# A change to a kernel

A Trainium2 kernel in Tile. Each change is traced through the code before it is run; then its result is given, and at the end why.

## The inputs

From the reference program:

~~~python
D_MODEL = 1024
BATCH = 1
SEQ = 512
DEPTH = 2
GRID_W = 64
N_MIXERS = 4
GROUP_WIDTH = D_MODEL // N_MIXERS
HEAD_DIM = 64
Q_BLOCK = 128
EPS = 1e-6
NA_HEADS = GROUP_WIDTH // HEAD_DIM
NA_WIN_ROWS = 8
NA_WIN_COLS = 16
DIFF_HEADS = GROUP_WIDTH // HEAD_DIM
DIFF_QK_DIM = HEAD_DIM // 2
DIFF_V_DIM = HEAD_DIM
GQA_HEADS = GROUP_WIDTH // HEAD_DIM
GQA_KV_HEADS = GQA_HEADS // 2
ROPE_THETA = 10000.0
MLA_HEADS = GROUP_WIDTH // HEAD_DIM
MLA_Q_LORA = GROUP_WIDTH
MLA_KV_LORA = GROUP_WIDTH // 2
MLA_NOPE_DIM = HEAD_DIM
MLA_ROPE_DIM = HEAD_DIM // 2
MLA_V_DIM = HEAD_DIM
D_FF = -(-8 * D_MODEL // (3 * 256)) * 256
IN_SIZES = (
    NA_HEADS * HEAD_DIM, NA_HEADS * HEAD_DIM, NA_HEADS * HEAD_DIM,
    DIFF_HEADS * 2 * DIFF_QK_DIM, DIFF_HEADS * 2 * DIFF_QK_DIM, DIFF_HEADS * DIFF_V_DIM,
    GQA_HEADS * HEAD_DIM, GQA_KV_HEADS * HEAD_DIM, GQA_KV_HEADS * HEAD_DIM,
    MLA_Q_LORA, MLA_KV_LORA, MLA_ROPE_DIM,
)
IN_WIDTH = sum(IN_SIZES)
def setup_inputs(seed: int = 0) -> dict:
    key = jax.random.key(seed)
    ks = jax.random.split(key, 21)
    def normal(k, shape, scale):
        return scale * jax.random.normal(k, shape, jnp.float32)
    def gain(k, shape):
        return 1.0 + normal(k, shape, 0.05)
    return {
        "x": normal(ks[0], (BATCH, SEQ, D_MODEL), 1.0),
        "pre_mix_norm": gain(ks[1], (DEPTH, D_MODEL)),
        "w_in": normal(ks[2], (DEPTH, D_MODEL, IN_WIDTH), D_MODEL ** -0.5),
        "na_rel_bias": normal(ks[3], (DEPTH, NA_HEADS, 2 * NA_WIN_ROWS - 1, 2 * NA_WIN_COLS - 1), 0.1),
        "diff_lambda_q1": normal(ks[4], (DEPTH, DIFF_QK_DIM), 0.1),
        "diff_lambda_k1": normal(ks[5], (DEPTH, DIFF_QK_DIM), 0.1),
        "diff_lambda_q2": normal(ks[6], (DEPTH, DIFF_QK_DIM), 0.1),
        "diff_lambda_k2": normal(ks[7], (DEPTH, DIFF_QK_DIM), 0.1),
        "diff_subln": gain(ks[8], (DEPTH, DIFF_V_DIM)),
        "gqa_q_norm": gain(ks[9], (DEPTH, HEAD_DIM)),
        "gqa_k_norm": gain(ks[10], (DEPTH, HEAD_DIM)),
        "mla_q_norm": gain(ks[11], (DEPTH, MLA_Q_LORA)),
        "mla_kv_norm": gain(ks[12], (DEPTH, MLA_KV_LORA)),
        "mla_w_uq": normal(ks[13], (DEPTH, MLA_Q_LORA, MLA_HEADS * (MLA_NOPE_DIM + MLA_ROPE_DIM)), MLA_Q_LORA ** -0.5),
        "mla_w_ukv": normal(ks[14], (DEPTH, MLA_KV_LORA, MLA_HEADS * (MLA_NOPE_DIM + MLA_V_DIM)), MLA_KV_LORA ** -0.5),
        "w_o": normal(ks[15], (DEPTH, MIX_WIDTH, D_MODEL), MIX_WIDTH ** -0.5),
        "post_mix_norm": gain(ks[16], (DEPTH, D_MODEL)),
        "pre_ffn_norm": gain(ks[17], (DEPTH, D_MODEL)),
        "ffn_w_gate_up": normal(ks[18], (DEPTH, D_MODEL, 2 * D_FF), D_MODEL ** -0.5),
        "ffn_w_down": normal(ks[19], (DEPTH, D_FF, D_MODEL), D_FF ** -0.5),
        "post_ffn_norm": gain(ks[20], (DEPTH, D_MODEL)),
    }
def setup_inputs(seed=0):
    import zlib
    import numpy as np
    out = dict(_drawn_inputs(seed))
    spreads = {}
    factors = {'na_rel_bias': 3.024,
     'diff_lambda_q2': 15.057,
     'gqa_q_norm': 8.0,
     'gqa_k_norm': 8.0,
     'mla_q_norm': 7.344,
     'mla_kv_norm': 4.343,
     'diff_lambda_q1': 2.822}
    for name, (base, spread) in spreads.items():
        noise = np.random.default_rng([zlib.crc32(name.encode()), seed]).standard_normal(out[name].shape)
        drawn = base * np.exp(spread * noise) if base else spread * noise
        out[name] = __import__('jax').numpy.asarray(drawn.astype(out[name].dtype))
    for name, factor in factors.items():
        out[name] = (out[name] * factor).astype(out[name].dtype)
    return out
~~~

## The kernel

This version passes the check below. Parts that the changes do not touch are left out, as marked.

~~~python
import math
from contextlib import ExitStack
import concourse.bass as bass
import concourse.tile as tile
from concourse import mybir
from concourse.masks import make_identity
from concourse._compat import with_exitstack
F32 = mybir.dt.float32
F32R = mybir.dt.float32r
AF = mybir.ActivationFunctionType
ALU = mybir.AluOpType
AX = mybir.AxisListType
P = 128
S = 512
D = 1024
DEPTH = 2
EPS = 1e-6
NT = S // P
ND = D // P
NF = 2816 // P
CH = 1024
ATTN_SCALE = 64 ** -0.5
DIFF_SCALE = 32 ** -0.5
MLA_SCALE = 96 ** -0.5
NA_K0 = (0, 64, 192, 256)
@with_exitstack
def encoder_kernel(
    ctx: ExitStack,
    tc: tile.TileContext,
    x, win_f, win_v, win_g, win_m, wuq, wukv, wo, wgu, wdn, nrm, natab, alibi,
    gqw, mlw, subw, lamv, cosg, sing, cosk, sink, cosq, sinq, out,
):
    nc = tc.nc
    V, A, G, PE, SP = nc.vector, nc.scalar, nc.gpsimd, nc.tensor, nc.sync
    const = ctx.enter_context(tc.tile_pool(name="const", bufs=1))
    wp = ctx.enter_context(tc.tile_pool(name="wp", bufs=1))
    gp = ctx.enter_context(tc.tile_pool(name="gp", bufs=1))
    sm = ctx.enter_context(tc.tile_pool(name="sm", bufs=1))
    ps = ctx.enter_context(tc.tile_pool(name="ps", bufs=1, space=bass.MemoryType.PSUM))
    PSB = {"mm": 3, "sc": 2, "tp": 2, "av": 1}
    def bank(tag):
        return ps.tile([P, 512], F32, name=f"ps_{tag}", tag=tag, bufs=PSB[tag])
    def small(n, tag, bufs=8):
        return sm.tile([P, n], F32, name=tag, tag=tag, bufs=bufs)
    ident = const.tile([P, P], F32, name="ident")
    make_identity(nc, ident)
    mhalf = const.tile([P, 8], F32, name="mhalf")
    V.memset(mhalf, -0.5)
    bones = const.tile([P, 2], F32, name="bones")
# ... lines 50 to 52 left out
    cosg_t = const.tile([P, NT, 64], F32, name="cosg_t")
    sing_t = const.tile([P, NT, 64], F32, name="sing_t")
    cosk_t = const.tile([P, NT, 32], F32, name="cosk_t")
    sink_t = const.tile([P, NT, 32], F32, name="sink_t")
    xs = gp.tile([P, NT, D], F32, name="xs")
    def load_norm(l, j, w):
        SP.dma_start(w, nrm[l, j])
        return w
    wcnt = [0]
    def load_w(src, n, lo_eng="v"):
        raw = wp.tile([P, CH], F32, name="raw", tag="raw", bufs=2)
        hi = wp.tile([P, CH], F32R, name="whi", tag="whi", bufs=4)
        lo = wp.tile([P, CH], F32R, name="wlo", tag="wlo", bufs=4)
        SP.dma_start(raw[:, :n], src)
        A.activation(hi[:, :n], raw[:, :n], AF.Copy)
        e = G if lo_eng == "g" else V
        e.tensor_tensor(lo[:, :n], raw[:, :n], hi[:, :n].bitcast(F32), ALU.subtract)
        return hi, lo
    def rstd_from(ss, n, inv):
        r = small(n, "rs")
        V.tensor_scalar(r, ss, inv, EPS, ALU.mult, ALU.add)
        o = small(n, "rstd")
        G.tensor_tensor(o, r, mhalf[:, :n], ALU.pow)
        return o
    def rstd_sum(ss):
        st = small(1, "sst")
        V.tensor_tensor(st, ss[:, 0:1], ss[:, 1:2], ALU.add)
        return rstd_from(st, 1, 1.0 / D)
    def split(dst_hi, dst_lo, src, scale=None):
        if scale is None:
            A.activation(dst_hi, src, AF.Copy)
            V.tensor_tensor(dst_lo, src, dst_hi.bitcast(F32), ALU.subtract)
        else:
            A.activation(dst_hi, src, AF.Copy if isinstance(scale, float) else AF.Identity, scale=scale)
            V.scalar_tensor_tensor(dst_lo, src, scale, dst_hi.bitcast(F32), ALU.mult, ALU.subtract)
    def mm3(o, lh, ll, rh, rl, start, stop):
        PE.matmul(o, lh, rh, start=start, stop=False)
        PE.matmul(o, ll, rh, start=False, stop=False)
        PE.matmul(o, lh, rl, start=False, stop=stop)
    def prenorm_tile(t, w, hT_h, hT_l, half):
        ss = small(2, "ss")
        for h in range(2):
            A.activation(half("jk"), xs[:, t, h * 512:(h + 1) * 512], AF.Square, accum_out=ss[:, h:h + 1])
        r = rstd_sum(ss)
        for g in range(2):
            sl = slice(g * 512, (g + 1) * 512)
            xn = half("xn")
            V.scalar_tensor_tensor(xn, xs[:, t, sl], r, w[:, sl], ALU.mult, ALU.mult)
            tp = bank("tp")
            for j in range(4):
                PE.transpose(tp[:, j * P:(j + 1) * P], xn[:, j * P:(j + 1) * P], ident)
            tv = tp.rearrange("p (j q) -> p j q", j=4)
            split(hT_h[:, 4 * g:4 * g + 4, t * P:(t + 1) * P],
                  hT_l[:, 4 * g:4 * g + 4, t * P:(t + 1) * P], tv)
    def postnorm_tile(t, halves, w, half):
        ss = small(2, "ss")
        for h in range(2):
            A.activation(half("jk"), halves[h], AF.Square, accum_out=ss[:, h:h + 1])
        r = rstd_sum(ss)
        for h in range(2):
            sl = slice(h * 512, (h + 1) * 512)
            u = half("u")
            V.scalar_tensor_tensor(u, halves[h], r, w[:, sl], ALU.mult, ALU.mult)
            V.tensor_tensor(xs[:, t, sl], xs[:, t, sl], u, ALU.add)
    def new_hT():
        h = gp.tile([P, ND, S], F32R, name="hT_h", tag="hT_h")
        lo = gp.tile([P, ND, S], F32R, name="hT_l", tag="hT_l")
        return h, lo
    def mixers(l, hT_h, hT_l, ap):
        done = set()
        def stk():
            return ap.tile([P, S], F32R, name="stk", tag="stk", bufs=18)
        def tmp():
            return ap.tile([P, S], F32, name="tmp", tag="tmp", bufs=2)
        def new_mix():
            return ap.tile([P, S], F32, name="mix", tag="mix", bufs=ND)
        def new_p():
            return ap.tile([P, S], F32, name="p", tag="p", bufs=6)
        def new_v(n):
            return ap.tile([P, NT, n, P], F32R, name="v", tag=f"v{n}", bufs=n // 2)
        def new_tab():
            return ap.tile([P, CH], F32, name="tab", tag="tab", bufs=2)
        def proj_feat(src):
            hi, lo = load_w(src, 1024, "g")
            o = bank("mm")
            for d in range(ND):
                sl = slice(d * P, (d + 1) * P)
                mm3(o, hi[:, sl], lo[:, sl], hT_h[:, d, :], hT_l[:, d, :], d == 0, d == ND - 1)
                if d % 2 == 1:
                    yield 1.3
            return o
        def load_tok(src, n, e="g"):
            return [load_w(src[c], 2 * n, e) for c in range(4)]
        def proj_tok(ws, n, t):
            o = bank("mm")
            for d in range(ND):
                hi, lo = ws[d // 2]
                sl = slice((d % 2) * n, (d % 2) * n + n)
                tt = slice(t * P, (t + 1) * P)
                mm3(o[:, :n], hT_h[:, d, tt], hT_l[:, d, tt], hi[:, sl], lo[:, sl], d == 0, d == ND - 1)
                if d % 2 == 1:
                    yield 1.3
            return o
        def hl(src, scale=None):
            h, lo = stk(), stk()
            split(h, lo, src, scale)
            return h, lo
        def cp(dst, src):
            SP.dma_start(dst.bitcast(F32), src.bitcast(F32))
        def put_v(vt, t, src):
            s_ = src.rearrange("p (h c) -> p h c", c=64)
            split(vt[:, t, :, 0:64], vt[:, t, :, 64:128], s_)
        def pair_q(o, scale):
            h, lo = hl(o, scale)
            qa, qb = stk(), stk()
            cp(qa[0:64, :], h[0:64, :])
            cp(qa[64:128, :], lo[0:64, :])
            cp(qb[0:64, :], h[64:128, :])
            cp(qb[64:128, :], lo[64:128, :])
            return qa, qb
        def pair_k(o):
            h, lo = hl(o)
            res = []
            for b in range(2):
                kh, kl = stk(), stk()
                for c in range(2):
                    cp(kh[c * 64:c * 64 + 64, :], h[b * 64:b * 64 + 64, :])
                    cp(kl[c * 64:c * 64 + 64, :], lo[b * 64:b * 64 + 64, :])
                res.append((kh, kl))
            return res
# ... lines 183 to 192 left out
        nlam = small(1, "nlam", 1)
        V.tensor_tensor(nlam, le[:, 1:2], le[:, 0:1], ALU.subtract)
        V.tensor_scalar(nlam, nlam, -lambda_init, None, ALU.add)
        sw = small(1, "sw", 1)
        SP.dma_start(sw, subw[l])
        V.tensor_scalar(sw, sw, 1.0 - lambda_init, None, ALU.mult)
        gw = ap.tile([P, P], F32, name="gw", tag="gw", bufs=1)
        SP.dma_start(gw, gqw[l])
        mw = small(3, "mw", 1)
        SP.dma_start(mw, mlw[l])
        vts = {}
        Q = {}
        K = {}
        def proj_stream():
            def diff_stacks(pr):
                def build(o, scale, lay, dma):
                    if dma:
                        hls = hl(o, scale)
                        res = [stk() for _ in range(4)]
                        for j in range(4):
                            for c in range(4):
                                cp(res[j][32 * c:32 * c + 32, :], hls[lay[c]][32 * j:32 * j + 32, :])
                        return res
                    res = [stk() for _ in range(4)]
                    blk = [[r_[32 * c:32 * c + 32, :] for c in range(4)] for r_ in res]
                    h1, l1 = lay.index(0), lay.index(1)
                    h2, l2 = 3 - lay[::-1].index(0), 3 - lay[::-1].index(1)
                    for j in range(4):
                        A.activation(blk[j][h1], o[32 * j:32 * j + 32, :], AF.Copy, scale=scale)
                        V.scalar_tensor_tensor(blk[j][l1], o[32 * j:32 * j + 32, :], scale, blk[j][h1].bitcast(F32),
                                               ALU.mult, ALU.subtract)
                    for j in range(4):
                        G.tensor_scalar(blk[j][h2], blk[j][h1].bitcast(F32), 1.0, 1.0, ALU.mult, ALU.mult)
                        if j % 2:
                            V.tensor_copy(blk[j][l2], blk[j][l1].bitcast(F32))
                        else:
                            A.activation(blk[j][l2], blk[j][l1].bitcast(F32), AF.Copy)
                    return res
                o = yield from proj_feat(win_f[l, 2 * pr])
                qs = build(o, DIFF_SCALE, (0, 0, 1, 1), pr > 0)
                o = yield from proj_feat(win_f[l, 2 * pr + 1])
                ks = build(o, 1.0, (0, 1, 0, 1), pr > 0)
                for hh in range(2):
                    Q["df", 2 * pr + hh] = qs[2 * hh:2 * hh + 2]
                    K["df", 2 * pr + hh] = ks[2 * hh:2 * hh + 2]
                done.add(f"df{pr}")
            ws = load_tok(win_v[l], 512, "v")
            vts["na"], vts["df"] = new_v(4), new_v(4)
            for t in range(NT):
                o = yield from proj_tok(ws, 512, t)
                put_v(vts["na"], t, o[:, 0:256])
                put_v(vts["df"], t, o[:, 256:512])
            done.add("v")
            yield from diff_stacks(0)
            yield from diff_stacks(1)
            if l == 0:
                SP.dma_start(cosk_t, cosk)
                SP.dma_start(sink_t, sink)
                SP.dma_start(cosg_t, cosg)
                SP.dma_start(sing_t, sing)
            ws = load_tok(win_m[l], 416)
            kr = tmp().rearrange("p (t c) -> p t c", t=NT)
            G.memset(kr[:, :, 0:64], 0.0)
            cn = [new_mix().rearrange("p (t c) -> p t c", t=NT) for _ in range(3)]
            for t in range(NT):
                o = yield from proj_tok(ws, 416, t)
                jk = tmp()
                ss = small(2, "mss")
                A.activation(jk[:, 0:256], o[:, 0:256], AF.Square, accum_out=ss[:, 0:1])
                A.activation(jk[:, 256:384], o[:, 256:384], AF.Square, accum_out=ss[:, 1:2])
                V.tensor_scalar(ss[:, 0:1], ss[:, 0:1], 0.5, None, ALU.mult)
                r = rstd_from(ss, 2, 1.0 / 128)
                for j in range(3):
                    V.tensor_scalar(cn[j][:, t, :], o[:, j * P:(j + 1) * P], r[:, j // 2:j // 2 + 1], None, ALU.mult)
                ks_ = small(32, "kst", 2)
                V.tensor_tensor(kr[:, t, 64:96], o[:, 384:416], cosk_t[:, t, :], ALU.mult)
                V.tensor_tensor(ks_[:, 0:16], o[:, 400:416], sink_t[:, t, 0:16], ALU.mult)
                V.tensor_tensor(ks_[:, 16:32], o[:, 384:400], sink_t[:, t, 16:32], ALU.mult)
                V.tensor_tensor(kr[:, t, 64:96], kr[:, t, 64:96], ks_, ALU.add)
            for pr in range(2):
                o = yield from proj_feat(win_f[l, 4 + 2 * pr])
                qs = pair_q(o, ATTN_SCALE)
                o = yield from proj_feat(win_f[l, 5 + 2 * pr])
                ks = pair_k(o)
                for hh in range(2):
                    Q["na", 2 * pr + hh] = qs[hh]
                    K["na", 2 * pr + hh] = ks[hh]
                done.add(f"na{pr}")
            cT = []
            for j in range(3):
                tp = bank("tp")
                for t in range(NT):
                    PE.transpose(tp[:, t * P:(t + 1) * P], cn[j][:, t, :], ident)
                h, lo = stk(), stk()
                split(h, lo, tp, mw[:, j:j + 1])
                cT.append((h, lo))
                yield 0.5
            tp = bank("tp")
            for t in range(NT):
                PE.transpose(tp[0:96, t * P:(t + 1) * P], kr[:, t, 0:96], ident)
            krs = new_mix().bitcast(F32R)
            split(krs[64:96, :], krs[96:128, :], tp[64:96, :])
            uh, ul = load_w(wuq[l], 1024, "g")
            kh_, kl_ = load_w(wukv[l], 512, "g")
            yield 0.5
            def proj_q(m):
                o = bank("mm")
                for j in range(2):
                    sl = slice((j * 4 + m) * P, (j * 4 + m + 1) * P)
                    mm3(o, uh[:, sl], ul[:, sl], cT[j][0], cT[j][1], j == 0, j == 1)
                return o
            co, si = tmp(), tmp()
            SP.dma_start(co, cosq)
            SP.dma_start(si, sinq)
            o1 = proj_q(2)
            o2 = proj_q(3)
            V.scalar_tensor_tensor(co, o1, MLA_SCALE, co, ALU.mult, ALU.mult)
            V.scalar_tensor_tensor(si, o2, MLA_SCALE, si, ALU.mult, ALU.mult)
            V.tensor_tensor(co, co, si, ALU.add)
            yield 2.6
            qr = (new_mix().bitcast(F32R), new_mix().bitcast(F32R))
            split(qr[0], qr[1], co)
            vts["ml"] = new_v(4)
            for t in range(NT):
                o = bank("mm")
                tt = slice(t * P, (t + 1) * P)
                mm3(o[:, :256], cT[2][0][:, tt], cT[2][1][:, tt], kh_[:, 256:512], kl_[:, 256:512], True, True)
                put_v(vts["ml"], t, o[:, 0:256])
                yield 0.35
            st = [[None] * 4 for _ in range(4)]
            def ml_q(pr):
                o = proj_q(pr)
                for h in (2 * pr, 2 * pr + 1):
                    st[h][0], st[h][1] = stk(), stk()
                    hf = 64 * (h % 2)
                    split(st[h][0][0:64, :], st[h][1][0:64, :], o[hf:hf + 64, :], MLA_SCALE)
                    for i in range(2):
                        cp(st[h][i][64:96, :], qr[i][32 * h:32 * h + 32, :])
                    Q["ml", h] = st[h][0:2]
            def ml_k(pr):
                o = bank("mm")
                sl = slice(pr * P, (pr + 1) * P)
                mm3(o, kh_[:, sl], kl_[:, sl], cT[2][0], cT[2][1], True, True)
                for h in (2 * pr, 2 * pr + 1):
                    st[h][2], st[h][3] = stk(), stk()
                    hf = 64 * (h % 2)
                    split(st[h][2][0:64, :], st[h][3][0:64, :], o[hf:hf + 64, :])
                    for i in range(2):
                        cp(st[h][2 + i][64:96, :], krs[64 + 32 * i:96 + 32 * i, :])
                    K["ml", h] = st[h][2:4]
                done.add(f"ml{pr}")
            for pr in range(2):
                ml_q(pr)
                yield 1.3
                ml_k(pr)
                yield 0.65
            while ("na", 3) not in done:
                yield None
            ws = load_tok(win_g[l], 512)
            vts["gq"] = new_v(2)
            qa_, qb_ = new_tab(), new_tab()
            qk = [v_.rearrange("p (t c) -> p t c", t=NT) for v_ in (qa_[:, 0:S], qa_[:, S:2 * S], qb_[:, 0:S])]
            for t in range(NT):
                o = yield from proj_tok(ws, 512, t)
                jk = tmp()
                A.activation(jk[:, 0:384], o[:, 0:384], AF.Square)
                ss = small(6, "gss")
                V.tensor_reduce(ss, jk[:, 0:384].rearrange("p (a b) -> p a b", a=6), AX.X, ALU.add)
                r = rstd_from(ss, 6, 1.0 / 64)
                nf = tmp()[:, 0:384]
                n = nf.rearrange("p (a b) -> p a b", a=6)
                V.tensor_tensor(n, o[:, 0:384].rearrange("p (a b) -> p a b", a=6),
                                r.rearrange("p (a b) -> p a b", b=1).broadcast_to([P, 6, 64]), ALU.mult)
                put_v(vts["gq"], t, o[:, 384:512])
                for a, b, c in ((0, 4, 0), (4, 6, 64)):
# ... lines 368 to 382 left out
            def tposed(j):
                tp = bank("tp")
                for t in range(NT):
                    PE.transpose(tp[:, t * P:(t + 1) * P], qk[j][:, t, :], ident)
                return tp
# ... lines 388 to 396 left out
        stream = proj_stream()
        def pump(us):
            while us > 0:
                c = next(stream, None)
                if c is None:
                    return
                us -= c
        def need(key):
            while key not in done:
                next(stream)
        def softmax_raw(o, bias, dst):
# ... lines 408 to 411 left out
            else:
                n = bias.shape[-1]
                src, sgn = ap.tile([P, S], F32, name="s", tag="s", bufs=2)[:, :n], -1.0
# ... lines 415 to 421 left out
        def soft_step(hd, qt):
            kind, i = hd["key"]
            q, k = Q[hd["key"]], K[hd["key"]]
            tt = slice(qt * P, (qt + 1) * P)
            p1 = new_p()
            hd["p"].append(p1)
            if kind == "df":
                p2 = ap.tile([P, S], F32, name="p2", tag="p2", bufs=1)
                rs = []
                for s_, p in ((0, p1), (1, p2)):
                    o = bank("sc")
                    PE.matmul(o, q[s_][:, tt], k[s_], start=True, stop=True)
                    rs.append(softmax_raw(o, hd["tab"][:, 384 - P * qt:896 - P * qt], p))
                G.tensor_scalar(p2, p2, rs[1], nlam, ALU.mult, ALU.mult)
                V.scalar_tensor_tensor(p1, p1, rs[0], p2, ALU.mult, ALU.add)
                return
            o = bank("sc")
            b = None
            k0, n = (NA_K0[qt], 256) if kind == "na" else (0, S)
            o, pd = o[:, :n], p1[:, k0:k0 + n]
            if kind == "ml":
                mm3(o, q[0][0:96, tt], q[1][0:96, tt], k[0][0:96, :], k[1][0:96, :], True, True)
            else:
                PE.matmul(o, q[:, tt], k[0][:, k0:k0 + n], start=True, stop=False)
                PE.matmul(o, q[:, tt], k[1][:, k0:k0 + n], start=False, stop=True)
            if kind == "na":
                b = hd["tab"][:, qt * 256:qt * 256 + 256]
                lo, hi = (qt // 2) * P, (qt // 2) * P + 384
                for a0, a1 in ((lo, k0), (k0 + n, hi)):
                    if a1 > a0:
                        G.memset(p1[:, a0:a1], 0.0)
            r = softmax_raw(o, b, pd)
            G.tensor_scalar(pd, pd, r, 1.0, ALU.mult, ALU.mult)
        def key_tiles(u):
            hd, qp, kp = u
            if hd["key"][0] == "na":
                return [qp, qp + 1] if kp == 0 else [qp + 2]
            return [2 * kp, 2 * kp + 1]
        def tp_step(u):
            hd, qp, kp = u
            tp = bank("tp")
            kts = key_tiles(u)
            for k, kt in enumerate(kts):
                for q in range(2):
                    c = (2 * k + q) * P
                    PE.transpose(tp[:, c:c + P], hd["p"][2 * qp + q][:, kt * P:(kt + 1) * P], ident)
            ph = ap.tile([P, S], F32R, name="pTh", tag="pTh", bufs=2)
            pl = ap.tile([P, S], F32R, name="pTl", tag="pTl", bufs=2)
            n = len(kts) * 256
            split(ph[:, :n], pl[:, :n], tp[:, :n])
            hd["pT"][qp, kp] = (ph, pl)
        def av_step(u):
            hd, qp, kp = u
            if qp == 0 and kp == 0:
                hd["av"] = bank("av")
            kind, i = hd["key"]
            vt = vts[kind]
            j = i // 2 if kind == "gq" else i
            o = hd["av"][:, qp * 256:qp * 256 + 256]
            kts = key_tiles(u)
            for k, kt in enumerate(kts):
                for w, pt in enumerate(hd["pT"][qp, kp]):
                    PE.matmul(o, vt[:, kt, j, :], pt[:, k * 256:k * 256 + 256],
                              start=(kp == 0 and k == 0 and w == 0), stop=(kp == 1 and k == len(kts) - 1 and w == 1))
            if qp == 1 and kp == 1:
                fin_step(hd)
        def fin_step(hd):
            up = ap.tile([64, S], F32, name="avu", tag="avu", bufs=1)
            A.activation(up, hd["av"][64:128, :], AF.Copy)
            hf = hd["half"] * 64
            V.tensor_tensor(mix[hd["e"]][hf:hf + 64, :], hd["av"][0:64, :], up, ALU.add)
            if hd["key"][0] == "df" and hd["half"] == 1:
                later.append([1, subln(mix[hd["e"]])])
        def subln(m):
            sq = tmp()
            A.activation(sq, m, AF.Square)
            yield
            o = bank("tp")
            for qt in range(NT):
                PE.matmul(o[:, 2 * qt:2 * qt + 2], sq[:, qt * P:(qt + 1) * P], bones, start=True, stop=True)
            r = rstd_from(o[:, 0:8], 8, 1.0 / 64)
            rv = tmp()
            V.tensor_copy(rv.rearrange("p (a d) -> p a d", a=8),
                          r.rearrange("p (a b) -> p a b", b=1).broadcast_to([P, 8, 64]))
            yield
            yield
            o2 = bank("tp")
            for qt in range(NT):
                PE.transpose(o2[:, qt * P:(qt + 1) * P], rv[:, qt * P:(qt + 1) * P], ident)
            V.scalar_tensor_tensor(m, m, sw, o2, ALU.mult, ALU.mult)
        later = []
        units = []
        rates = {"df": 2.0, "na": 1.6, "ml": 1.3, "gq": 0}
        for kind, e0 in (("df", 2), ("na", 0), ("ml", 6), ("gq", 4)):
            for i in range(4):
                hd = dict(key=(kind, i), e=e0 + i // 2, half=i % 2, p=[], pT={})
                units += [(hd, u // 2, u % 2) for u in range(4)]
        mix = [None] * ND
        LAG = 4
        for n in range(len(units) + LAG + 1):
            if n < len(units):
                hd, a, b = units[n]
                kind, i = hd["key"]
                if a == 0 and b == 0:
                    done.add(hd["key"])
                    need(f"{kind}{i // 2}")
                    if hd["half"] == 0:
                        mix[hd["e"]] = new_mix()
                    if kind in ("df", "na"):
                        hd["tab"] = new_tab()
                        if kind == "df":
                            SP.dma_start(hd["tab"][:, :896], alibi[i])
                        else:
                            SP.dma_start(hd["tab"], natab[l, i])
                soft_step(hd, 2 * a + b)
            for g in list(later):
                if next(g[1], 0) == 0:
                    later.remove(g)
            if LAG <= n < len(units) + LAG:
                tp_step(units[n - LAG])
            if n > LAG:
                av_step(units[n - LAG - 1])
            if n < len(units):
                pump(rates[kind])
        for g in later:
            for _ in g[1]:
                pass
        def half(kind):
            tag, n = {"jk": ("s", 2), "u": ("tmp", 2), "xn": ("pTh", 2)}[kind]
            return ap.tile([P, S], F32, name=kind, tag=tag, bufs=n)
        return mix, stk, half, new_p, new_tab
    E_ORDER = [2, 3, 0, 1, 6, 7, 4, 5]
    def out_proj(l, mix, stk, half, new_p, new_tab):
        w1 = load_norm(l, 1, new_tab())
        w2 = load_norm(l, 2, new_tab())
        mh, ml = {}, {}
        for e in E_ORDER:
            mh[e], ml[e] = stk(), stk()
            A.activation(mh[e], mix[e], AF.Copy)
            G.tensor_tensor(ml[e], mix[e], mh[e].bitcast(F32), ALU.subtract)
        hT = new_hT()
        y0 = [new_p() for _ in range(NT)]
        for h in range(2):
            ws = [load_w(wo[l, h, c], 1024) for c in range(4)]
            for t in range(NT):
                o = bank("mm")
                tt = slice(t * P, (t + 1) * P)
                for i, e in enumerate(E_ORDER):
                    hi, lo = ws[i // 2]
                    sl = slice((i % 2) * 512, (i % 2) * 512 + 512)
                    mm3(o, mh[e][:, tt], ml[e][:, tt], hi[:, sl], lo[:, sl], i == 0, i == ND - 1)
                if h == 0:
                    A.activation(y0[t], o, AF.Copy)
                else:
                    postnorm_tile(t, [y0[t], o], w1, half)
                    prenorm_tile(t, w2, hT[0], hT[1], half)
        return hT
    def ffn(l, fp, hT):
        hT_h, hT_l = hT
        ah = fp.tile([P, NF, S], F32R, name="ah", tag="ah", bufs=1)
        al = fp.tile([P, NF, S], F32R, name="al", tag="al", bufs=1)
        def half(kind):
            tag, n = {"jk": ("jk", 1), "u": ("sg", 3), "xn": ("xn", 2)}[kind]
            return fp.tile([P, S], F32, name=kind, tag=tag, bufs=n)
        def gu_mm(o, wt, c0, c1):
            hi, lo = wt
            for d in range(ND):
                sl = slice(d * P, (d + 1) * P)
                mm3(o[:, c0:c1], hi[:, sl], lo[:, sl], hT_h[:, d, c0:c1], hT_l[:, d, c0:c1], d == 0, d == ND - 1)
        first = []
        for f in range(2):
            for j, tag in ((0, "mm"), (1, "sc")):
                wt = load_w(wgu[l, f, j], 1024)
                o = bank(tag)
                gu_mm(o, wt, 0, 256)
                first.append((o, wt))
        for o, wt in first:
            gu_mm(o, wt, 256, 512)
        for f in range(NF):
            if f < 2:
                o2 = [first[2 * f][0], first[2 * f + 1][0]]
            else:
                o2 = []
                for j, tag in ((0, "mm"), (1, "sc")):
                    wt = load_w(wgu[l, f, j], 1024)
                    o = bank(tag)
                    gu_mm(o, wt, 0, S)
                    o2.append(o)
            sg = half("u")
            A.activation(sg, o2[0], AF.Silu)
            V.tensor_tensor(sg, sg, o2[1], ALU.mult)
            A.activation(ah[:, f, :], sg, AF.Copy)
            G.tensor_tensor(al[:, f, :], sg, ah[:, f, :].bitcast(F32), ALU.subtract)
        w1 = load_norm(l, 3, fp.tile([P, D], F32, name="nw", tag="nw", bufs=2))
        last = l == DEPTH - 1
        hT = None
        if not last:
            w2 = load_norm(l + 1, 0, fp.tile([P, D], F32, name="nw", tag="nw", bufs=2))
            hT = new_hT()
        acc = [[bank("tp"), bank("tp")], [bank("av"), bank("mm")], [bank("sc"), bank("sc")], [bank("mm"), bank("mm")]]
        LAST = 4
        def dn(f, t, wt, hs=(0, 1)):
            hi, lo = wt
            tt = slice(t * P, (t + 1) * P)
            for h in hs:
                sl = slice(h * 512, (h + 1) * 512)
                mm3(acc[t][h], ah[:, f, tt], al[:, f, tt], hi[:, sl], lo[:, sl], f == 0, f == NF - 1)
        for f in range(NF - LAST):
            wt = load_w(wdn[l, f], 1024)
            for t in range(NT):
                dn(f, t, wt)
        wts = [load_w(wdn[l, f], 1024) for f in range(NF - LAST, NF)]
        for t in range(NT):
            for h in range(2):
                for i in range(LAST):
                    dn(NF - LAST + i, t, wts[i], (h,))
            postnorm_tile(t, acc[t], w1, half)
            if last:
                SP.dma_start(out[t * P:(t + 1) * P, :], xs[:, t, :])
            else:
                prenorm_tile(t, w2, hT[0], hT[1], half)
        return hT
    with tc.tile_pool(name="pn", bufs=1) as pn:
        SP.dma_start(xs[:, 0, :], x[:, 0, :])
        w = load_norm(0, 0, pn.tile([P, D], F32, name="nw", tag="nw", bufs=1))
        for t in range(1, NT):
            SP.dma_start(xs[:, t, :], x[:, t, :])
        hT = new_hT()
        for t in range(NT):
            prenorm_tile(t, w, hT[0], hT[1], lambda k: pn.tile([P, S], F32, name="pnt", tag="pnt" + k, bufs=2 if k == "jk" else 4))
    for l in range(DEPTH):
        with tc.tile_pool(name=f"ap{l}", bufs=1) as ap:
            hT = out_proj(l, *mixers(l, hT[0], hT[1], ap))
        with tc.tile_pool(name=f"fp{l}", bufs=1) as fp:
            hT = ffn(l, fp, hT)
_INS = ["x", "win_f", "win_v", "win_g", "win_m", "wuq", "wukv", "wo", "wgu", "wdn", "nrm", "natab", "alibi",
        "gqw", "mlw", "subw", "lamv", "cosg", "sing", "cosk", "sink", "cosq", "sinq"]
_OUTS = [((512, 1024), "float32")]
def _rope_tables(pos, d):
    import numpy as np
    inv = (np.float32(10000.0) ** (-np.arange(0, d, 2, dtype=np.float32) / np.float32(d))).astype(np.float32)
    ang = pos.astype(np.float32)[:, None] * inv[None, :]
    c, s = np.cos(ang), np.sin(ang)
    return np.concatenate([c, c], 1), np.concatenate([-s, s], 1)
def _layout(inp):
# ... lines 667 to 669 left out
    xc = a["x"].reshape(8, 64, D).transpose(1, 0, 2).reshape(S, D)
    r["x"] = xc.reshape(NT, P, D).transpose(1, 0, 2)
    wi = a["w_in"].reshape(DEPTH, ND, P, 2464)
    def feat(c0):
        return wi[:, :, :, c0:c0 + P].transpose(0, 2, 1, 3).reshape(DEPTH, P, ND * P)
    def tok(cols):
        w = wi[:, :, :, cols]
        n = w.shape[-1]
        return w.reshape(DEPTH, 4, 2, P, n).transpose(0, 1, 3, 2, 4).reshape(DEPTH, 4, P, 2 * n)
# ... lines 679 to 688 left out
    order = [2, 3, 0, 1, 6, 7, 4, 5]
# ... lines 690 to 708 left out
    pr = np.arange(P)[:, None]
# ... lines 710 to 715 left out
    r["subw"] = np.tile(a["diff_subln"], (1, 2))[:, :, None]
# ... lines 717 to 720 left out
    cc, sc = _rope_tables(pos % 64, 32)
# ... lines 722 to 726 left out
    r["cosq"], r["sinq"] = np.tile(cp_.T, (4, 1)), np.tile(sp_.T, (4, 1))
    return r
def kernel(**inputs):
# ... lines 730 to 737 left out
    for name in _INS:
        a = _np.ascontiguousarray(laid[name], dtype=_np.float32)
        arrays[f"in_{name}_dram"] = a
        args.append(nc.dram_tensor(f"in_{name}_dram", a.shape, _mybir.dt.from_np(a.dtype), kind="ExternalInput").ap())
    for i, (shape, dtype) in enumerate(_OUTS):
        dt = _mybir.dt.from_np(_np.dtype(dtype))
        args.append(nc.dram_tensor(f"out_{i}_dram", shape, dt, kind="ExternalOutput").ap())
# ... lines 745 to 749 left out
~~~

## The check

Each version is built for the chip and then run in the instruction-level simulator with its race detector on. The run must end, and the outputs must be finite and agree with the reference within bounds. A version can fail by a data race, a semaphore race, a deadlock, NaN or inf, wrong values, a read of memory that it has not written, or a refusal by the build. The simulator fills memory that was never written with NaN and refuses most reads of bytes that still belong to an earlier tile. Tile gives a tile its slot at its first write; tiles of one tag take their slots in the order in which the code first writes them, while other ready work may be reordered; a deadlock over slots is found when the kernel is built.

## Change 1, to the kernel above

~~~diff
--- before.py
+++ after.py
@@ -23,6 +23,21 @@
 DIFF_SCALE = 32 ** -0.5
 MLA_SCALE = 96 ** -0.5
 NA_K0 = (0, 64, 192, 256)
+class PinnedTensor:
+    def __init__(self, tc):
+        self.tc, self.prev = tc, None
+    def _pin(self, ins):
+        if self.prev is not None:
+            self.tc.add_manual_dep(
+                ins.ins, self.prev,
+                mybir.DependencyInfo(mybir.DependencyClass.NoSync, mybir.DependencyReason.DATA),
+                reason="tensor engine order",
+            )
+        self.prev = ins.ins.name
+    def matmul(self, *a, **k):
+        self._pin(self.tc.nc.tensor.matmul(*a, **k))
+    def transpose(self, *a, **k):
+        self._pin(self.tc.nc.tensor.transpose(*a, **k))
 @with_exitstack
 def encoder_kernel(
     ctx: ExitStack,
@@ -31,7 +46,8 @@
     gqw, mlw, subw, lamv, cosg, sing, cosk, sink, cosq, sinq, out,
 ):
     nc = tc.nc
-    V, A, G, PE, SP = nc.vector, nc.scalar, nc.gpsimd, nc.tensor, nc.sync
+    V, A, G, SP = nc.vector, nc.scalar, nc.gpsimd, nc.sync
+    PE = PinnedTensor(tc)
     const = ctx.enter_context(tc.tile_pool(name="const", bufs=1))
     wp = ctx.enter_context(tc.tile_pool(name="wp", bufs=1))
     gp = ctx.enter_context(tc.tile_pool(name="gp", bufs=1))
@@ -94,16 +110,20 @@
         for h in range(2):
             A.activation(half("jk"), xs[:, t, h * 512:(h + 1) * 512], AF.Square, accum_out=ss[:, h:h + 1])
         r = rstd_sum(ss)
+        xns = []
         for g in range(2):
             sl = slice(g * 512, (g + 1) * 512)
-            xn = half("xn")
-            V.scalar_tensor_tensor(xn, xs[:, t, sl], r, w[:, sl], ALU.mult, ALU.mult)
-            tp = bank("tp")
-            for j in range(4):
-                PE.transpose(tp[:, j * P:(j + 1) * P], xn[:, j * P:(j + 1) * P], ident)
-            tv = tp.rearrange("p (j q) -> p j q", j=4)
-            split(hT_h[:, 4 * g:4 * g + 4, t * P:(t + 1) * P],
-                  hT_l[:, 4 * g:4 * g + 4, t * P:(t + 1) * P], tv)
+            xns.append(half("xn"))
+            V.scalar_tensor_tensor(xns[g], xs[:, t, sl], r, w[:, sl], ALU.mult, ALU.mult)
+        def turn():
+            for g in range(2):
+                tp = bank("tp")
+                for j in range(4):
+                    PE.transpose(tp[:, j * P:(j + 1) * P], xns[g][:, j * P:(j + 1) * P], ident)
+                tv = tp.rearrange("p (j q) -> p j q", j=4)
+                split(hT_h[:, 4 * g:4 * g + 4, t * P:(t + 1) * P],
+                      hT_l[:, 4 * g:4 * g + 4, t * P:(t + 1) * P], tv)
+        return turn
     def postnorm_tile(t, halves, w, half):
         ss = small(2, "ss")
         for h in range(2):
@@ -118,7 +138,7 @@
         h = gp.tile([P, ND, S], F32R, name="hT_h", tag="hT_h")
         lo = gp.tile([P, ND, S], F32R, name="hT_l", tag="hT_l")
         return h, lo
-    def mixers(l, hT_h, hT_l, ap):
+    def mixers(l, hT_h, hT_l, turns, ap):
         done = set()
         def stk():
             return ap.tile([P, S], F32R, name="stk", tag="stk", bufs=18)
@@ -203,6 +223,9 @@
         vts = {}
         Q = {}
         K = {}
+        def gate(key):
+            while key not in done:
+                yield None
         def proj_stream():
             def diff_stacks(pr):
                 def build(o, scale, lay, dma):
@@ -240,11 +263,23 @@
             vts["na"], vts["df"] = new_v(4), new_v(4)
             for t in range(NT):
                 o = yield from proj_tok(ws, 512, t)
+                if turns:
+                    turns.pop(0)()
                 put_v(vts["na"], t, o[:, 0:256])
                 put_v(vts["df"], t, o[:, 256:512])
             done.add("v")
             yield from diff_stacks(0)
             yield from diff_stacks(1)
+            def na_stacks(pr):
+                o = yield from proj_feat(win_f[l, 4 + 2 * pr])
+                qs = pair_q(o, ATTN_SCALE)
+                o = yield from proj_feat(win_f[l, 5 + 2 * pr])
+                ks = pair_k(o)
+                for hh in range(2):
+                    Q["na", 2 * pr + hh] = qs[hh]
+                    K["na", 2 * pr + hh] = ks[hh]
+                done.add(f"na{pr}")
+            yield from na_stacks(0)
             if l == 0:
                 SP.dma_start(cosk_t, cosk)
                 SP.dma_start(sink_t, sink)
@@ -269,15 +304,7 @@
                 V.tensor_tensor(ks_[:, 0:16], o[:, 400:416], sink_t[:, t, 0:16], ALU.mult)
                 V.tensor_tensor(ks_[:, 16:32], o[:, 384:400], sink_t[:, t, 16:32], ALU.mult)
                 V.tensor_tensor(kr[:, t, 64:96], kr[:, t, 64:96], ks_, ALU.add)
-            for pr in range(2):
-                o = yield from proj_feat(win_f[l, 4 + 2 * pr])
-                qs = pair_q(o, ATTN_SCALE)
-                o = yield from proj_feat(win_f[l, 5 + 2 * pr])
-                ks = pair_k(o)
-                for hh in range(2):
-                    Q["na", 2 * pr + hh] = qs[hh]
-                    K["na", 2 * pr + hh] = ks[hh]
-                done.add(f"na{pr}")
+            yield from na_stacks(1)
             cT = []
             for j in range(3):
                 tp = bank("tp")
@@ -341,13 +368,17 @@
                         cp(st[h][2 + i][64:96, :], krs[64 + 32 * i:96 + 32 * i, :])
                     K["ml", h] = st[h][2:4]
                 done.add(f"ml{pr}")
-            for pr in range(2):
-                ml_q(pr)
-                yield 1.3
-                ml_k(pr)
-                yield 0.65
-            while ("na", 3) not in done:
-                yield None
+            yield from gate(("na", 2))
+            ml_q(0)
+            yield 1.3
+            yield from gate(("na", 3))
+            ml_k(0)
+            yield 0.65
+            yield from gate(("ml", 0))
+            ml_q(1)
+            yield 1.3
+            ml_k(1)
+            yield 0.65
             ws = load_tok(win_g[l], 512)
             vts["gq"] = new_v(2)
             qa_, qb_ = new_tab(), new_tab()
@@ -490,9 +521,13 @@
             A.activation(up, hd["av"][64:128, :], AF.Copy)
             hf = hd["half"] * 64
             V.tensor_tensor(mix[hd["e"]][hf:hf + 64, :], hd["av"][0:64, :], up, ALU.add)
-            if hd["key"][0] == "df" and hd["half"] == 1:
-                later.append([1, subln(mix[hd["e"]])])
-        def subln(m):
+            if hd["half"] == 1:
+                if hd["key"][0] == "df":
+                    later.append(subln(hd["e"]))
+                else:
+                    final.add(hd["e"])
+        def subln(e):
+            m = mix[e]
             sq = tmp()
             A.activation(sq, m, AF.Square)
             yield
@@ -509,9 +544,64 @@
             for qt in range(NT):
                 PE.transpose(o2[:, qt * P:(qt + 1) * P], rv[:, qt * P:(qt + 1) * P], ident)
             V.scalar_tensor_tensor(m, m, sw, o2, ALU.mult, ALU.mult)
+            final.add(e)
+        def half(kind):
+            tag, n = {"jk": ("s", 2), "u": ("tmp", 2), "xn": ("p", 6)}[kind]
+            return ap.tile([P, S], F32, name=kind, tag=tag, bufs=n)
+        def out_stream():
+            w1 = load_norm(l, 1, new_tab())
+            w2 = load_norm(l, 2, new_tab())
+            mh, ml = {}, {}
+            def mm_e(o, ws, t, i):
+                e = E_ORDER[i]
+                tt = slice(t * P, (t + 1) * P)
+                hi, lo = ws[i // 2]
+                sl = slice((i % 2) * 512, (i % 2) * 512 + 512)
+                mm3(o, mh[e][:, tt], ml[e][:, tt], hi[:, sl], lo[:, sl], i == 0, i == ND - 1)
+            ws = [load_w(wo[l, 0, c], 1024) for c in range(4)]
+            banks = [bank("mm") for _ in range(3)]
+            for i, e in enumerate(E_ORDER):
+                if i == 5:
+                    yield from gate(("gq", 2))
+                while e not in final:
+                    yield None
+                mh[e], ml[e] = stk(), stk()
+                A.activation(mh[e], mix[e], AF.Copy)
+                G.tensor_tensor(ml[e], mix[e], mh[e].bitcast(F32), ALU.subtract)
+                if i == ND - 1:
+                    break
+                for t in range(3):
+                    mm_e(banks[t], ws, t, i)
+                    yield 0.64
+                if i == ND - 2:
+                    while "soft" not in done:
+                        yield None
+                    banks.append(bank("sc"))
+                    for k in range(ND - 1):
+                        mm_e(banks[3], ws, 3, k)
+                        yield 0.64
+            y0 = []
+            for t in range(NT):
+                mm_e(banks[t], ws, t, ND - 1)
+                y0.append(new_p())
+                A.activation(y0[t], banks[t], AF.Copy)
+            ws = [load_w(wo[l, 1, c], 1024) for c in range(4)]
+            hT = new_hT()
+            turns = []
+            for t in range(NT):
+                o = bank("mm")
+                for i in range(ND):
+                    mm_e(o, ws, t, i)
+                if t >= 2:
+                    turns.pop(0)()
+                postnorm_tile(t, [y0[t], o], w1, half)
+                turns.append(prenorm_tile(t, w2, hT[0], hT[1], half))
+            res.append((hT, turns))
+        res = []
+        final = set()
         later = []
         units = []
-        rates = {"df": 2.0, "na": 1.6, "ml": 1.3, "gq": 0}
+        rates = {"df": 2.4, "na": 1.4, "ml": 1.4, "gq": 0.84}
         for kind, e0 in (("df", 2), ("na", 0), ("ml", 6), ("gq", 4)):
             for i in range(4):
                 hd = dict(key=(kind, i), e=e0 + i // 2, half=i % 2, p=[], pT={})
@@ -525,6 +615,10 @@
                 if a == 0 and b == 0:
                     done.add(hd["key"])
                     need(f"{kind}{i // 2}")
+                    if (kind, i) == ("gq", 0):
+                        while next(stream, None) is not None:
+                            pass
+                        stream = out_stream()
                     if hd["half"] == 0:
                         mix[hd["e"]] = new_mix()
                     if kind in ("df", "na"):
@@ -533,50 +627,27 @@
                             SP.dma_start(hd["tab"][:, :896], alibi[i])
                         else:
                             SP.dma_start(hd["tab"], natab[l, i])
+                    if n == 0:
+                        pump(5.0)
                 soft_step(hd, 2 * a + b)
+                rate = rates[kind]
+                pump(rate / 2)
+            else:
+                done.add("soft")
+                rate = 2.0
             for g in list(later):
-                if next(g[1], 0) == 0:
+                if next(g, 0) == 0:
                     later.remove(g)
             if LAG <= n < len(units) + LAG:
                 tp_step(units[n - LAG])
+            pump(rate / 2)
             if n > LAG:
                 av_step(units[n - LAG - 1])
-            if n < len(units):
-                pump(rates[kind])
-        for g in later:
-            for _ in g[1]:
-                pass
-        def half(kind):
-            tag, n = {"jk": ("s", 2), "u": ("tmp", 2), "xn": ("pTh", 2)}[kind]
-            return ap.tile([P, S], F32, name=kind, tag=tag, bufs=n)
-        return mix, stk, half, new_p, new_tab
+        for _ in stream:
+            pass
+        return res[0]
     E_ORDER = [2, 3, 0, 1, 6, 7, 4, 5]
-    def out_proj(l, mix, stk, half, new_p, new_tab):
-        w1 = load_norm(l, 1, new_tab())
-        w2 = load_norm(l, 2, new_tab())
-        mh, ml = {}, {}
-        for e in E_ORDER:
-            mh[e], ml[e] = stk(), stk()
-            A.activation(mh[e], mix[e], AF.Copy)
-            G.tensor_tensor(ml[e], mix[e], mh[e].bitcast(F32), ALU.subtract)
-        hT = new_hT()
-        y0 = [new_p() for _ in range(NT)]
-        for h in range(2):
-            ws = [load_w(wo[l, h, c], 1024) for c in range(4)]
-            for t in range(NT):
-                o = bank("mm")
-                tt = slice(t * P, (t + 1) * P)
-                for i, e in enumerate(E_ORDER):
-                    hi, lo = ws[i // 2]
-                    sl = slice((i % 2) * 512, (i % 2) * 512 + 512)
-                    mm3(o, mh[e][:, tt], ml[e][:, tt], hi[:, sl], lo[:, sl], i == 0, i == ND - 1)
-                if h == 0:
-                    A.activation(y0[t], o, AF.Copy)
-                else:
-                    postnorm_tile(t, [y0[t], o], w1, half)
-                    prenorm_tile(t, w2, hT[0], hT[1], half)
-        return hT
-    def ffn(l, fp, hT):
+    def ffn(l, fp, hT, turns):
         hT_h, hT_l = hT
         ah = fp.tile([P, NF, S], F32R, name="ah", tag="ah", bufs=1)
         al = fp.tile([P, NF, S], F32R, name="al", tag="al", bufs=1)
@@ -595,6 +666,7 @@
                 o = bank(tag)
                 gu_mm(o, wt, 0, 256)
                 first.append((o, wt))
+            turns.pop(0)()
         for o, wt in first:
             gu_mm(o, wt, 256, 512)
         for f in range(NF):
@@ -635,25 +707,32 @@
             for h in range(2):
                 for i in range(LAST):
                     dn(NF - LAST + i, t, wts[i], (h,))
+            if turns and t >= 2:
+                turns.pop(0)()
             postnorm_tile(t, acc[t], w1, half)
             if last:
                 SP.dma_start(out[t * P:(t + 1) * P, :], xs[:, t, :])
             else:
-                prenorm_tile(t, w2, hT[0], hT[1], half)
-        return hT
+                turns.append(prenorm_tile(t, w2, hT[0], hT[1], half))
+        return hT, turns
     with tc.tile_pool(name="pn", bufs=1) as pn:
         SP.dma_start(xs[:, 0, :], x[:, 0, :])
         w = load_norm(0, 0, pn.tile([P, D], F32, name="nw", tag="nw", bufs=1))
         for t in range(1, NT):
             SP.dma_start(xs[:, t, :], x[:, t, :])
         hT = new_hT()
+        turns = []
         for t in range(NT):
-            prenorm_tile(t, w, hT[0], hT[1], lambda k: pn.tile([P, S], F32, name="pnt", tag="pnt" + k, bufs=2 if k == "jk" else 4))
+            tn = prenorm_tile(t, w, hT[0], hT[1], lambda k: pn.tile([P, S], F32, name="pnt", tag="pnt" + k, bufs=2 if k == "jk" else 8))
+            if t < 2:
+                tn()
+            else:
+                turns.append(tn)
     for l in range(DEPTH):
         with tc.tile_pool(name=f"ap{l}", bufs=1) as ap:
-            hT = out_proj(l, *mixers(l, hT[0], hT[1], ap))
+            hT, turns = mixers(l, hT[0], hT[1], turns, ap)
         with tc.tile_pool(name=f"fp{l}", bufs=1) as fp:
-            hT = ffn(l, fp, hT)
+            hT, turns = ffn(l, fp, hT, turns)
 _INS = ["x", "win_f", "win_v", "win_g", "win_m", "wuq", "wukv", "wo", "wgu", "wdn", "nrm", "natab", "alibi",
         "gqw", "mlw", "subw", "lamv", "cosg", "sing", "cosk", "sink", "cosq", "sinq"]
 _OUTS = [((512, 1024), "float32")]
~~~

### Trace

1. Hunks in order.
 - `PinnedTensor` chains every matmul and transpose to the previous one by a NoSync edge.
 - `prenorm_tile` returns `turn`, which takes "tp" banks and writes hT later.
 - `mixers` takes `turns`, and `gate` is new.
 - Two turns move into the first token projection.
 - `na_stacks(0)` moves ahead of the MLA projection, `na_stacks(1)` after it ("stk", "mm").
 - `ml_q`/`ml_k` are gated on head starts ("stk").
 - `subln` takes `e`, with a `final` set.
 - `out_stream` replaces `out_proj` ("mm" three held, one "sc", "stk", "p", "tab").
 - `rates` change, with two pumps per unit plus `pump(5.0)`.
 - `ffn` pops turns between its matmuls; "pnt" xn buffers go 4 to 8.

2. Pin direction. `add_manual_dep(ins.ins, self.prev, ...)` puts the edge from the new instruction to the earlier one, so the later waits to be issued behind the earlier. The tensor engine's order therefore becomes the order of the code. Work on other engines may still be reordered, but any tensor instruction whose slot needs a later tensor instruction is now a cycle. Each tag must be checked against that.

3. Position of the stream for l = 0. `need("df0")` runs the 16 yields of the v projection and the 8 of df0, stopping at df1 q, d=1. `pump(5.0)` takes four yields of 1.3 and ends at df1 k, d=1. With rate 2.4 each `pump(rate / 2)` has 1.2, so one yield.
 - n=0: k d3, d5. n=1: d7, then na0 q d1. n=2: d3, d5. n=3: d7, then `pair_q` and na0 k d1.
 - n=4: d3, d5. n=5: d7, then `pair_k` and MLA token t0 d1.

4. Is "stk" (18) too small for the earlier na0? df0 and df1 keep 16 tiles. The q hl pair takes the remaining two; qa and qb come at n=3 after head 0's last `soft_step`, which frees four. At n=5 `pair_k` wants six with four free, so its last two wait for head 1, whose scores end at n=7. Those two are written by DMA, and no tensor instruction before n=16 reads them. The k bank is released by hl, which has slots. No cycle arises here.

5. Continuing the stream. The MLA projection has 16 yields, the first at n=5. n=6 to n=12 take fourteen more, so n=13 takes the last and then na1 q d1. n=14: d3, d5. n=15: d7, then `pair_q` and k d1. From n=16 the rate is 1.4, so each pump has 0.7.
 - n=16: d3, d5. n=17: d7; the second pump runs `pair_k`, cT[0] (0.5), cT[1] (0.5).
 - n=18: first pump cT[2], then the kr transposes and `load_w(wuq[l], ...)`; second pump `proj_q(2)`, `proj_q(3)`, yield 2.6.
 - n=19: first pump `vts["ml"] = new_v(4)`, then t=0 and t=1 (0.35 each, leaving 0). Second pump: t=2 and t=3.

6. "stk" here: na0 has 6, na1 has 6, cT has 6, exactly 18 once the hl pairs are copied. `ml_q(0)` at n=24 follows the release of na heads 0 and 1; `ml_k(0)` at n=28 follows head 2; `ml_q(1)` at n=32 follows head 3; `ml_k(1)` can use the slots of cT[0] and cT[1]. This closes by the three gates.

7. Can `vts["ml"]` get a slot at n=19? `new_v` gives tag "v4" with `bufs=n // 2`, which is 2. The slots hold `vts["na"]` and `vts["df"]`.
 - The last reader of df's v is `av_step(units[15])`, df head 3. `av_step(units[n - LAG - 1])` with LAG 4 places it at n=20.
 - At n=19 only `av_step(units[14])` is written, itself after both pumps.
 - The na v is read until unit 31, at n=36.
 So `put_v(vts["ml"], 0, ...)` cannot write until the matmuls of n=20 have run.

8. Do the tensor instructions between depend on that write? Each t takes `o = bank("mm")`, and PSB gives "mm" three banks. The banks of `proj_q` are freed by the two `V.scalar_tensor_tensor` lines.
 - t=0, 1, 2 fill the three banks.
 - Each bank is freed only when `put_v(vts["ml"], t, o[:, 0:256])` has read it, and that split writes the slot that is not there.
 - The matmul of t=3 therefore waits for t=0's bank, which waits for df's v, which waits for `av_step(units[15])`.
 - That `av_step` is behind t=3 in the pinned order.
 The circle is t=3 matmul, bank of t=0, `put_v`, slot of "v4", av matmuls of unit 15, t=3 matmul.

9. Could another order escape? Without the pin the scheduler could run unit 15's av matmuls ahead of t=3. `_pin` removes that choice. No yield separates t=3 from n=19: the second pump has 0.7 and takes both t=2 and t=3. The count does not depend on omitted lines: every yield used is printed.

10. Remaining places.
 - `out_stream` holds three "mm" banks, but the projection stream is drained before it starts; its fourth bank is "sc" only after "soft".
 - `turn` reads xn tiles of a pool whose `with` has ended (pn into ap0, ap into fp, fp0 into ap1). How pool exit treats later readers is not settled by the printed lines, and the verdict does not rest on it.
 - `xn` with tag "p" has six buffers beside four y0, so the third tile's xn waits for the first turn; the pop at `t >= 2` precedes it.
 - New operands stay on engines that may use them.

11. Weighing. The cycle in step 8 is certain on every schedule because each link is a slot, a data dependency or a pin, and it is found when the kernel is built. The pool lifetime question is only possible. The forecast is a deadlock over slots in layer 0's MLA value projection.

Verdict before the run: it deadlocks (chance of passing: 10 in 100).

### Result

The version deadlocked.

~~~text
DeadlockException: Deadlock detected!
Tile sw_6174 (needed by I-6175, InstDMACopy from kernel.py::217) is waiting for a slot of tag 'sw' (without tag= or offset=, a tile's tag is its name) of pool 'sm' (bufs=1); all of that tag's slots are held by sw_201.
Tile whi_2158 (needed by I-2161, InstActivation from kernel.py::83) is waiting for a slot of tag 'whi' (without tag= or offset=, a tile's tag is its name) of pool 'wp' (bufs=4); all of that tag's slots are held by whi_1619, whi_1625, whi_2146, whi_2152.
Tile raw_2825 (needed by I-2828, InstDMACopy from kernel.py::82) is waiting for a slot of tag 'raw' (without tag= or offset=, a tile's tag is its name) of pool 'wp' (bufs=2); all of that tag's slots are held by raw_2157, raw_2163.
Tile v_1681 (needed by I-1686, InstActivation from kernel.py::99) is waiting for a slot of tag 'v4' of pool 'ap0' (bufs=2); all of that tag's slots are held by v_232, v_233.
Tile ps_mm_1709 (needed by I-1710, InstMatmult from kernel.py::38) is waiting for a slot of tag 'mm' of pool 'ps' (bufs=3); all of that tag's slots are held by ps_mm_1682, ps_mm_1688, ps_mm_1703.
Tile p_1778 (needed by I-1782, InstMemset from kernel.py::483) is waiting for a slot of tag 'p' (without tag= or offset=, a tile's tag is its name) of pool 'ap0' (bufs=6); all of that tag's slots are held by p_1472, p_1519, p_1587, p_1664, p_1721, p_1750.
Tile tab_1968 (needed by I-1969, InstDMACopy from kernel.py::629) is waiting for a slot of tag 'tab' (without tag= or offset=, a tile's tag is its name) of pool 'ap0' (bufs=2); all of that tag's slots are held by tab_1719, tab_1839.
If the tiles on a line above must be live at the same time, raise bufs= for their tag or give some of them another tag.
  line 824, in kernel: with _tile.TileContext(nc) as tc:
~~~

## Trying a fix

Steps 7 and 8 of the trace found this: `v_1681` is the MLA value tile, `v_232` and `v_233` hold both "v4" slots, and `ps_mm_1709` is the fourth token's bank behind `ps_mm_1682`, `ps_mm_1688` and `ps_mm_1703`. The allocation must follow `av_step(units[15])`, so the gate on `("na", 2)` moves ahead of it.

~~~diff
--- before.py
+++ after.py
@@ -340,4 +340,5 @@
             qr = (new_mix().bitcast(F32R), new_mix().bitcast(F32R))
             split(qr[0], qr[1], co)
+            yield from gate(("na", 2))
             vts["ml"] = new_v(4)
             for t in range(NT):
@@ -369,5 +370,4 @@
                     K["ml", h] = st[h][2:4]
                 done.add(f"ml{pr}")
-            yield from gate(("na", 2))
             ml_q(0)
             yield 1.3
~~~

The value projection now starts at n=24, while the last reader of the df values is written at n=20, so no pinned matmul stands before the release it needs. `ml_q(0)` moves to n=25, still ahead of `ml_k(0)` at n=28, and the "stk" counts stay at 18. No space is added. The remaining risks are tiles read after their pool's `with` has ended, and slot orders in left-out lines of later phases. A pass is likelier than not. Chance of passing: 76 in 100.

The patched version passed the check.

The run confirms that the gate ahead of `new_v(4)` lets the build finish and the outputs pass; the patched version was not run on a chip. It cures the fault and keeps the pin and both pumps. It moves the value projection from n=19 to n=24; in change 1 the pumps of n=20 to n=23 already stopped at the same gate. A marker set when df head 3 finishes would open at n=21. "The allocation must follow `av_step(units[15])`" was too strict. With three "mm" banks the allocation and the matmuls of the first three tokens may be written before it, and only the fourth token's matmuls, which wait for a bank, have to follow it.

## Why change 1 failed

The rule, from the code and the message: with the tensor engine's order pinned, no tensor instruction may need a slot that a later one frees.

In the passing kernel no pin fixed that order, and its single pump came after `av_step`. By its rates `new_v` falls at n=21, behind unit 15 (a recount, not run).

On a chip. The build stops while the instructions are being ordered, so no program exists and nothing reaches a chip.

The trace in hindsight. The forecast before the run was right. Steps 7 and 8 decided it and hold, with step 5's pump count, which placed all four value tokens at n=19.

Step 10 left open the turns that read xn tiles after their pool closes; the patched version keeps them and passes the check. Its "stk" plan from steps 4 and 6 stands there too. No deciding step rested on a left-out line.

To carry over. When a change pins the tensor engine's order and moves work earlier, check each new tile of a full tag: the tensor instructions that free its slot must be written before any tensor instruction that waits, directly or through a bank or another tile, on that tile's first write.
